# A change to a kernel

A Trainium2 kernel in Tile. Each change is traced through the code before it is run; then its result is given, and at the end why.

## The inputs

From the reference program:

~~~python
D_MODEL = 1024
BATCH = 1
SEQ = 128
DEPTH = 2
DEC_BATCH = 1
DEC_SEQ = 1024
PAST_LEN = 128
GRID_W = 64
F32 = jnp.float32
MLA_HEADS = 8
QK_NOPE = 64
QK_ROPE = 32
QK_HEAD = QK_NOPE + QK_ROPE
V_HEAD = 64
Q_RANK = 256
KV_RANK = 128
ROPE_THETA = 10000.0
Q_BLOCK = 128
SSD_HEADS = 4
SSD_HEAD_DIM = 64
SSD_INNER = SSD_HEADS * SSD_HEAD_DIM
SSD_GROUPS = 2
SSD_STATE = 64
SSD_CONV = 5
SSD_CHUNK = 128
CM_CH = 256
CM_WIDTH = 31
D_FF = -(-8 * D_MODEL // (3 * 256)) * 256
N_MOD = 6
MLA_IN = Q_RANK + KV_RANK + QK_ROPE
SSD_XBC = SSD_INNER + 2 * SSD_GROUPS * SSD_STATE
SSD_IN = SSD_INNER + SSD_XBC + 2 * SSD_HEADS
CM_IN = 2 * CM_CH
OFF_SSD = MLA_IN
OFF_CM = MLA_IN + SSD_IN
IN_WIDTH = OFF_CM + CM_IN
MIX_WIDTH = MLA_HEADS * V_HEAD + SSD_INNER + CM_CH
kernel_name = 'hybrid_mla_ssd_conformer_dit_step'
_first_inputs = setup_inputs
_narrow_inputs = setup_inputs
~~~

The reference program's inputs, by name, type and shape:

~~~text
x_prompt: float32 [1, 128, 1024]
x_sample: float32 [1, 1024, 1024]
c: float32 [1, 1024]
cache_ckv: float32 [1, 2, 128, 128]
cache_krope: float32 [1, 2, 128, 32]
state_ssd: float32 [1, 2, 2, 4, 64, 64]
c_ctx: float32 [1024]
w_ada: float32 [2, 1024, 6144]
b_ada: float32 [2, 6144]
g_mix: float32 [2, 1024]
w_in: float32 [2, 1024, 1704]
g_q: float32 [2, 256]
w_uq: float32 [2, 256, 768]
g_kv: float32 [2, 128]
w_ukv: float32 [2, 128, 1024]
ssd_conv_w: float32 [2, 5, 512]
ssd_conv_b: float32 [2, 512]
ssd_dt_bias: float32 [2, 2, 4]
ssd_a_log: float32 [2, 2, 4]
ssd_d: float32 [2, 2, 4]
ssd_norm_g: float32 [2, 256]
cm_conv_w: float32 [2, 31, 256]
cm_conv_b: float32 [2, 256]
cm_ln_g: float32 [2, 256]
cm_ln_b: float32 [2, 256]
w_out: float32 [2, 1024, 1024]
g_ffn: float32 [2, 1024]
w_gate: float32 [2, 1024, 2816]
w_up: float32 [2, 1024, 2816]
w_down: float32 [2, 2816, 1024]
g_final: float32 [1024]
~~~

## The kernel

This version passes the check below. Parts that the changes do not touch are left out, as marked.

~~~python
import math
import numpy as np
import concourse.bass as bass
import concourse.tile as tile
from concourse import mybir
F32 = mybir.dt.float32
F32R = mybir.dt.float32r
I32 = mybir.dt.int32
AF = mybir.ActivationFunctionType
ALU = mybir.AluOpType
AX = mybir.AxisListType
L = 2
D = 1024
KD = 8
TP = 128
TS = 1024
T = TP + TS
CH = 384
NC3 = 3
FF = 2816
NF = FF // 128
NH = 8
NPAIR = 4
SCALE = 96 ** -0.5
RSQRT_MAGIC = float(0x5F3759DF)
XP = 2
XW = TP + TS + 3 * XP
CPD = 15
CW = TP + TS + 3 * CPD
CO = CW - 2 * CPD
PAR = {}
# ... lines 32 to 36 left out
NPAR = _o
ROW = {"dtb": 0, "alog": 8, "dd": 16, "gq": 24, "gkv": 280}
NROW = 408
CST = {n: 128 * i for i, n in enumerate(("ident", "LE", "GE", "GT", "LT", "perm"))}
NCST = 6 * 128 + 2
NRT = 2 * 9 * 32
AHEAD = 2000
def segs(c):
    return [(0, TP, 0), (TP, CH, 1)] if c == 0 else [(0, CH, 1)]
def build(tc, nc, ap, dbg=None):
    V, S, G, PE, Q = nc.vector, nc.scalar, nc.gpsimd, nc.tensor, nc.sync
    PSUM = bass.MemoryType.PSUM
    def pool(name, side="left", space=None, bufs=1):
        kw = {"space": space} if space is not None else {"side": side, "reuse_waits": "tile"}
        return tc.alloc_tile_pool(name=name, bufs=bufs, **kw)
    def dump(name, t):
        if dbg and name in dbg:
            Q.dma_start(ap["dbg_" + name], t)
    ps = pool("ps", space=PSUM)
    dram = pool("dram", space=bass.MemoryType.DRAM)
    const = pool("const")
    sm = pool("sm")
    wp = pool("wp")
    hl_pool = pool("hl")
    def bank(tag):
        n = {"A": 5, "T": 2, "V": 1}[tag]
        return ps.tile([128, 512], F32, tag=tag, name="ps" + tag, bufs=n)
    def add_to(eng, out, a, b):
        eng.tensor_tensor(out, a, b, ALU.add)
    def lo_part(eng, out, x, hi):
        eng.tensor_tensor(out, x, hi.bitcast(F32), ALU.subtract)
    def copy(out, x):
        S.activation(out, x, AF.Copy)
    def load_w(src, eng=None):
        n = src.free_size() if not isinstance(src.free_size, int) else src.free_size
        st = wp.tile([128, 1024], F32, tag="ws", name="ws", bufs=3)
        Q.dma_start(st[:, :n], src)
        wh = wp.tile([128, 1024], F32R, tag="wh", name="wh", bufs=4)
        wl = wp.tile([128, 1024], F32R, tag="wl", name="wl", bufs=4)
        copy(wh[:, :n], st[:, :n])
        lo_part(eng or G, wl[:, :n], st[:, :n], wh[:, :n])
        return wh, wl
    def mm3(out, terms):
        n = len(terms)
        for i, (sh, sl, mh, ml) in enumerate(terms):
            PE.matmul(out, sh, mh, start=i == 0, stop=False)
            PE.matmul(out, sh, ml, start=False, stop=False)
            PE.matmul(out, sl, mh, start=False, stop=i == n - 1)
    def hl_tile(name, dt=F32R):
        return hl_pool.tile([128, KD * CH], dt, tag="hl", name=name, bufs=6)
    def hl_chunk(name):
        return hl_tile(name).rearrange("p (k t) -> p k t", k=KD)
    cst = const.tile([128, NCST], F32, name="cst")
    par = const.tile([128, NPAR], F32, name="par")
    rows = const.tile([128, NROW], F32, name="rows")
    rt = const.tile([128, 2, 9, 32], F32, name="rt")
    gtlt = const.tile([128, 256], F32R, name="gtlt")
    ones = const.tile([128, 128], F32, name="ones")
    cond = const.tile([128, KD, 32], F32, name="cond")
    modT = [const.tile([128, 48, 2], F32, name=f"mod{l}") for l in range(L)]
    amod = [const.tile([128, 2, KD, 2], F32, name=f"am{l}") for l in range(L)]
    cin = const.tile([128, KD, 2], F32, name="cin")
# ... lines 99 to 105 left out
    ident = cst[:, 0:128]
# ... lines 107 to 111 left out
    def P(name, i):
        return par[:, PAR[name] + i:PAR[name] + i + 1]
    def small(w, tag, bufs=2):
        return sm.tile([128, w], F32, tag=tag, name=tag, bufs=bufs)
    def rsqrt(v, w):
        y = small(w, "ry")
        t = small(w, "rt")
        V.tensor_scalar(y.bitcast(I32), v.bitcast(I32), -0.5, RSQRT_MAGIC, ALU.mult, ALU.add)
        for _ in range(3):
            V.scalar_tensor_tensor(t, y, -0.5, y, ALU.mult, ALU.mult)
            V.tensor_mul(t, t, v)
            V.scalar_tensor_tensor(y, t, 1.5, y, ALU.add, ALU.mult)
        return y
    def spread(r, dg):
        dg = dg.rearrange("p (a b) -> p a b", a=3)
        V.tensor_mul(dg, ident.unsqueeze(1).to_broadcast([128, 3, 128]),
                     r.unsqueeze(2).to_broadcast([128, 3, 128]))
        b = bank("A")
        PE.matmul(b[:, :CH], ones, dg.rearrange("p a b -> p (a b)"), start=True, stop=True)
        return b
    def ada(l, r, q, ahead=None):
        with tc.high_priority(offset=ahead):
            b = bank("A")
            for k in range(0, KD, 2):
                st = wp.tile([128, 1024], F32, tag="ws", name="ws", bufs=3)
                Q.dma_start(st, ap["w_ada"][l, r, q, k // 2])
                for kk in range(2):
                    for j in range(4):
                        o = 512 * kk + 128 * j
                        PE.matmul(b[32 * j:32 * j + 32, :128], cond[:, k + kk, :], st[:, o:o + 128],
                                  start=k + kk == 0, stop=k + kk == KD - 1)
            m = sm.tile([128, 128], F32, tag="ms", name="ms", bufs=1)
            copy(m, b[:, :128])
            b = bank("T")
            PE.transpose(b[:, :128], m, ident)
            src = b[:, :128].rearrange("p (j c) -> p j c", j=4)[:, :, 0:2]
            bias = par[:, PAR["b_ada"] + 48 * l + 16 * r:PAR["b_ada"] + 48 * l + 16 * r + 16]
            bias = bias.rearrange("p (j q) -> p j q", j=4)[:, :, q].unsqueeze(2).to_broadcast([128, 4, 2])
            dst = modT[l][:, 16 * r:16 * r + 16, :].rearrange("p (j q) c -> p j q c", j=4)[:, :, q]
            V.tensor_add(dst, src, bias)
            for which, rr, base, nm in ((0, 0, 8, "g_mix"), (1, 2, 32, "g_ffn")):
                if r == rr and q == 3:
                    g = par[:, PAR[nm] + 8 * l:PAR[nm] + 8 * l + 8].unsqueeze(2).to_broadcast([128, KD, 2])
                    V.scalar_tensor_tensor(amod[l][:, which], modT[l][:, base:base + 8, :], 1.0, g,
                                           ALU.add, ALU.mult)
    def adas(l, rounds):
        for r in rounds:
            for q in range(4):
                ada(l, r, q, AHEAD)
                yield
    def drain(g):
        for _ in g:
            pass
    def ntile(p):
        return p.tile([128, CH], F32, tag="n", name="n", bufs=6)
    def norm_r(x, p):
        acc = [ntile(p), ntile(p)]
        for k in range(KD):
            sq = acc[k] if k < 2 else ntile(p)
            S.activation(sq, x[:, k, :], AF.Square)
            if k >= 2:
                add_to((G, V)[k % 2], acc[k % 2], sq, acc[k % 2])
        b = bank("T")
        for t in range(3):
            for i in range(2):
                PE.matmul(b[:, t:t + 1], acc[i][:, 128 * t:128 * t + 128], ones[:, 0:1], start=i == 0, stop=i == 1)
        v = small(3, "nv")
        V.tensor_scalar(v, b[:, 0:3], 1.0 / D, 1e-6, ALU.mult, ALU.add)
        rb = spread(rsqrt(v, 3), ntile(p))
        rs = ntile(p)
        copy(rs, rb[:, :CH])
        return rb, rs
    def norm_mod(x, c, l, which, p):
        rb, rs = norm_r(x, p)
        sh = 0 if which == 0 else 24
        hh, hl = hl_chunk("hh"), hl_chunk("hl")
        for k in range(KD):
# ... lines 189 to 191 left out
            for a, b, s in segs(c):
                av = amod[l][:, which, k, s:s + 1]
                sv = modT[l][:, sh + k, s:s + 1]
                if k % 2:
                    S.activation(hh[:, k, a:b], u[:, a:b], AF.Identity, bias=sv, scale=av)
                    V.tensor_scalar(u[:, a:b], u[:, a:b], av, sv, ALU.mult, ALU.add)
                    V.tensor_sub(hl[:, k, a:b], u[:, a:b], hh[:, k, a:b].bitcast(F32))
                else:
                    V.scalar_tensor_tensor(u[:, a:b], x[:, k, a:b], av, rb[:, a:b], ALU.mult, ALU.mult)
                    S.activation(hh[:, k, a:b], u[:, a:b], AF.Identity, bias=sv)
                    V.scalar_tensor_tensor(hl[:, k, a:b], u[:, a:b], sv, hh[:, k, a:b].bitcast(F32),
                                           ALU.add, ALU.subtract)
        return hh, hl
    xp = pool("x", side="right")
    np_ = pool("nrm")
    X = []
    for c in range(NC3):
        x = xp.tile([128, KD, CH], F32, tag=f"x{c}", name=f"x{c}")
        X.append(x)
    Q.dma_start(X[0], ap["xT"][:, 0])
    for q in range(4):
        ada(0, 0, q, 0)
    for c in (1, 2):
        Q.dma_start(X[c], ap["xT"][:, c])
    Q.dma_start(rt, ap["rt"])
    xs_dram = dram.tile([128, NC3, KD, CH], F32, name="xsave")
    H = [norm_mod(X[c], c, 0, 0, np_) for c in range(NC3)]
    for l in range(L):
        Q.dma_start(rows, ap["rows"][l].partition_broadcast(128))
        z_dram = dram.tile([128, 9, 256], F32, name=f"z{l}")
        m_dram = dram.tile([128, NC3, KD, CH], F32, name=f"mixed{l}")
        np_.release()
        xp.release()
        def h_terms(c, w):
            hh, hl = H[c]
            return [(w[0][:, 128 * k:128 * k + 128], w[1][:, 128 * k:128 * k + 128], hh[:, k], hl[:, k])
                    for k in range(KD)]
        r4 = pool("r4")
        def r4t(name):
            return r4.tile([128, CW], F32, tag="r4", name=name, bufs=5)
        w1p = pool("w1p")
        def tmp(w, tag, bufs, dt=F32):
            return w1p.tile([128, w], dt, tag=tag, name=tag, bufs=bufs)
        gw = [load_w(ap["w_fm"][l, 4 + m], (V, G)[m % 2]) for m in range(4)]
        xc = [r4t(f"raw{m}") for m in range(4)]
        for m in range(4):
            for a in (0, XP + TP, XW - XP):
                V.memset(xc[m][:, a:a + XP], 0.0)
        for c in range(NC3):
            for m in range(4):
                b0 = bank("A")
                mm3(b0[:, :CH], h_terms(c, gw[m]))
                for a, b, s in segs(c):
                    o = 384 * c + XP * (s + 1)
                    copy(xc[m][:, o + a:o + b], b0[:, a:b])
        nx = XW - 2 * XP
        for m in range(4):
            wx = 20 * l + 5 * m
            r2 = r4t("xt")
            V.tensor_scalar(r2[:, :nx], xc[m][:, 0:nx], P("xw", wx), P("xb", 4 * l + m), ALU.mult, ALU.add)
            for t in range(1, 5):
                V.scalar_tensor_tensor(r2[:, :nx], xc[m][:, t:t + nx], P("xw", wx + t), r2[:, :nx], ALU.mult, ALU.add)
            S.activation(xc[m][:, :nx], r2[:, :nx], AF.Silu)
        def xcol(t):
            return 128 * t + (XP if t else 0)
        NZ = 264
        wz = [load_w(ap[n][l]) for n in ("w_za", "w_zb", "w_zc")]
        dtr = sm.tile([128, 2, 9, 4], F32, tag="dtr", name="dtr", bufs=1)
        dtb = rows[:, 0:8].rearrange("p (d h) -> p d h", d=2)
        for t in range(9):
            b0 = bank("A")
            hh, hl = H[t // 3]
            o = 128 * (t % 3)
            mm3(b0[:, :NZ], [(hh[:, k, o:o + 128], hl[:, k, o:o + 128],
                              wz[k // 3][0][:, NZ * (k % 3):NZ * (k % 3) + NZ],
                              wz[k // 3][1][:, NZ * (k % 3):NZ * (k % 3) + NZ]) for k in range(KD)])
            zs = tmp(256, "y", 2)
            S.activation(zs, b0[:, :256], AF.Silu)
            Q.dma_start(z_dram[:, t], zs)
            V.tensor_add(dtr[:, :, t, :], b0[:, 256:264].rearrange("p (d h) -> p d h", d=2), dtb)
        def st_(name, w=72, dt=F32):
            return w1p.tile([128, w], dt, name=name)
        x0 = dtr.rearrange("p d c h -> p (d c h)")
        ax, e1, q1, s2, dt = st_("ax"), st_("e1"), st_("q1"), st_("s2"), st_("dt")
        V.scalar_tensor_tensor(ax, x0, -1.0, x0, ALU.mult, ALU.max)
        S.activation(e1, ax, AF.Exp, scale=-1.0)
        V.tensor_scalar_add(ax, e1, 2.0)
        V.reciprocal(ax, ax)
        V.tensor_mul(e1, e1, ax)
        V.tensor_mul(s2, e1, e1)
# ... lines 282 to 290 left out
        def v4(x):
            return x.rearrange("p (d c h) -> p d c h", d=2, c=9)
# ... lines 293 to 296 left out
        b0, b1 = bank("T"), bank("T")
# ... lines 298 to 310 left out
        xst = w1p.tile([128, 9, 256], F32, name="xst")
        Hin = w1p.tile([128, 9, 2, 128], F32, name="Hin")
# ... lines 313 to 350 left out
        for c in range(9):
# ... lines 352 to 361 left out
            for d in range(2):
# ... lines 363 to 368 left out
                E = tmp(512, "E", 2).rearrange("p (h t) -> p h t", h=4)
# ... lines 370 to 413 left out
        glu = [r4t(f"glu{j}") for j in range(2)]
# ... lines 415 to 478 left out
                def half(x, i):
                    return x.rearrange("p t (a h i) -> p t a h i", a=2, h=2)[:, :, :, i, :]
# ... lines 481 to 493 left out
        at = pool("at")
# ... lines 495 to 507 left out
        KT = []
# ... lines 509 to 514 left out
        vt = {}
        def prep_v(r):
            vv = hl_tile("vv", F32)[:, :2560].rearrange("p (t n) -> p t n", t=10)
            for t in range(10):
                b0 = bank("A")
                mm3(b0[:, :256], [(ckh[:, 128 * t:128 * t + 128], ckl[:, 128 * t:128 * t + 128],
                                   wkv[0][:, 512 + 256 * r:768 + 256 * r], wkv[1][:, 512 + 256 * r:768 + 256 * r])])
                copy(vv[:, t], b0[:, :256])
            vt[r] = vv
        def prep_r(r):
            q_ = at.tile([128, T], F32, tag="qr", name="qr", bufs=1)
            for c in range(NC3):
# ... lines 527 to 529 left out
                qw = at.tile([128, CH], F32, tag="qw", name="qw", bufs=1)
                tb = at.tile([128, 2, CH], F32, tag="tb", name="tb", bufs=1)
# ... lines 532 to 539 left out
        def prep_k(i):
            for a, b in ((0, 512), (512, 1024), (1024, 1280)):
                b0 = bank("A")
                mm3(b0[:, :b - a], [(wkv[0][:, 128 * i:128 * i + 128], wkv[1][:, 128 * i:128 * i + 128], ckh[:, a:b], ckl[:, a:b])])
                for j in range(2):
                    p0, p1 = 64 * j, 64 * j + 64
                    copy(KT[j][p0:p1, 0, a:b], b0[p0:p1, :b - a])
                    V.tensor_sub(KT[j][p0:p1, 1, a:b], b0[p0:p1, :b - a], KT[j][p0:p1, 0, a:b].bitcast(F32))
        def prep_q(i, c):
            b0 = bank("A")
            mm3(b0[:, :CH], [(wq[0][:, 512 * k + 128 * i:512 * k + 128 * i + 128], wq[1][:, 512 * k + 128 * i:512 * k + 128 * i + 128],
                              qch[:, k, CH * c:CH * c + CH], qcl[:, k, CH * c:CH * c + CH]) for k in range(2)])
            out = []
            for j in range(2):
                q = at.tile([128, 2, CH], F32R, tag=f"q{j}", name=f"q{j}", bufs=2)
                p0, p1 = 64 * j, 64 * j + 64
                copy(q[p0:p1, 0], b0[p0:p1, :CH])
                V.tensor_sub(q[p0:p1, 1], b0[p0:p1, :CH], q[p0:p1, 0].bitcast(F32))
                p0, p1 = 64 - 64 * j, 128 - 64 * j
                src = qr[i // 2][p0:p1, CH * c:CH * c + CH]
                mk = msk[p0:p1, i % 2:i % 2 + 1]
                S.activation(q[p0:p1, 0], src, AF.Copy, scale=mk)
                V.scalar_tensor_tensor(q[p0:p1, 1], src, mk, q[p0:p1, 0].bitcast(F32), ALU.mult, ALU.subtract)
                out.append(q)
            return out
        def scores(q, t):
            o = 128 * (t % 3)
            blocks = [(0, 128)] if t == 0 else [(128 + CH * b, CH) for b in range(3)]
            n = len(blocks)
            sl = small(8, "sl", 3)
            prs = []
            for j in range(2):
                pr = at.tile([128, T], F32, tag="P", name="P", bufs=4)
                mx = small(4, "mx", 3)
                bs = []
                for b, (k0, w) in enumerate(blocks):
                    b0 = bank("A")
                    bs.append(b0)
                    mm3(b0[:, :w], [(q[j][:, 0, o:o + 128], q[j][:, 1, o:o + 128], KT[j][:, 0, k0:k0 + w], KT[j][:, 1, k0:k0 + w])])
                    V.reduce_max(mx[:, b:b + 1], b0[:, :w], axis=AX.X)
                if n > 1:
                    V.reduce_max(mx[:, 3:4], mx[:, 0:3], axis=AX.X)
                V.tensor_scalar_mul(mx[:, 3:4], mx[:, 3:4] if n > 1 else mx[:, 0:1], -SCALE)
                for b, (k0, w) in enumerate(blocks):
                    S.activation(pr[:, CH * b:CH * b + w], bs[b][:, :w], AF.Exp, bias=mx[:, 3:4], scale=SCALE,
                                 accum_out=sl[:, 3 * j + b:3 * j + b + 1])
                prs.append(pr)
            lv = sl[:, 0:6].rearrange("p (j b) -> p j b", j=2)
            if n > 1:
                V.reduce_sum(sl[:, 6:8], lv, axis=AX.X)
                V.reciprocal(sl[:, 6:8], sl[:, 6:8])
            else:
                V.reciprocal(sl[:, 6:8], lv[:, :, 0])
            return prs, sl
        def attend(i, t, prs, sl, mo):
            vv = vt[i // 2]
            kts = [0] if t == 0 else list(range(1, 10))
            ob = bank("V")
            for a in range(0, len(kts), 2):
                grp = kts[a:a + 2]
                tb = bank("T")
                for u in range(len(grp)):
                    for j in range(2):
                        PE.transpose(tb[:, 256 * u + 128 * j:256 * u + 128 * j + 128],
                                     prs[j][:, 128 * (a + u):128 * (a + u) + 128], ident)
                pt = at.tile([128, 512], F32, tag="pt", name="pt", bufs=3)
                w = 256 * len(grp)
                if a % 4:
                    V.tensor_copy(pt[:, :w], tb[:, :w])
                else:
                    copy(pt[:, :w], tb[:, :w])
                for u, kt in enumerate(grp):
                    for j in range(2):
                        h = 2 * (i % 2) + j
                        PE.matmul(ob[64 * j:64 * j + 64, :128], vv[:, kt, 64 * h:64 * h + 64],
                                  pt[:, 256 * u + 128 * j:256 * u + 128 * j + 128],
                                  start=kt == kts[0], stop=kt == kts[-1])
            dl = at.tile([128, 2, 128], F32, tag="dl", name="dl", bufs=2)
            V.tensor_tensor(dl, ident.unsqueeze(1).to_broadcast([128, 2, 128]),
                            sl[:, 6:8].unsqueeze(2).to_broadcast([128, 2, 128]), ALU.mult)
            rb = bank("T")
            for j in range(2):
                PE.matmul(rb[64 * j:64 * j + 64, :128], ones[:, 0:64], dl[:, j], start=True, stop=True)
            rs = at.tile([128, 128], F32, tag="rs", name="rs", bufs=2)
            copy(rs, rb[:, :128])
            V.tensor_mul(mo[:, 128 * (t % 3):128 * (t % 3) + 128], ob[:, :128], rs)
            if t % 3 == 2:
                Q.dma_start(m_dram[:, t // 3, i], mo)
        acc = [None, None]
        def conv_taps(j):
            w0 = 62 * l + 31 * j
            acc[j] = r4t(f"acc{j}")
            if j == 0:
                V.tensor_scalar(acc[j][:, :CO], glu[j][:, 0:CO], P("cw", w0), P("cb", 2 * l + j), ALU.mult, ALU.add)
            else:
                G.tensor_scalar(acc[j][:, :CO], glu[j][:, 0:CO], P("cw", w0), P("cb", 2 * l + j), ALU.mult, ALU.add)
                ct = r4t("ct")
            yield
            for t in range(1, 31):
                if j == 0:
                    V.scalar_tensor_tensor(acc[j][:, :CO], glu[j][:, t:t + CO], P("cw", w0 + t), acc[j][:, :CO],
                                           ALU.mult, ALU.add)
                else:
                    G.tensor_scalar(ct[:, :CO], glu[j][:, t:t + CO], P("cw", w0 + t), 1.0, ALU.mult, ALU.mult)
                    add_to(G, acc[j][:, :CO], ct[:, :CO], acc[j][:, :CO])
                yield
        def conv_norm(c):
            sg_ = [(a, b, 384 * c + CPD * s) for a, b, s in segs(c)]
            b0 = bank("A")
            for a, b, o in sg_:
                for j in range(2):
                    PE.matmul(b0[:, a:b], ones, acc[j][:, o + a:o + b], start=j == 0, stop=j == 1)
            cen = at.tile([128, 2, CH], F32, tag="tb", name="cen", bufs=1)
            for a, b, o in sg_:
                for j in range(2):
                    V.scalar_tensor_tensor(cen[:, j, a:b], b0[:, a:b], -1.0 / 256, acc[j][:, o + a:o + b],
                                           ALU.mult, ALU.add)
            sq = at.tile([128, CH], F32, tag="qw", name="lsq", bufs=1)
            b0 = bank("T")
            for j in range(2):
                S.activation(sq, cen[:, j], AF.Square)
                for t in range(3):
                    PE.matmul(b0[:, 4 * t + j:4 * t + j + 1], sq[:, 128 * t:128 * t + 128], ones[:, 0:1], start=True, stop=True)
            v = small(3, "nv")
            V.reduce_sum(v, b0[:, 0:12].rearrange("p (t j) -> p t j", t=3)[:, :, 0:2], axis=AX.X)
            V.tensor_scalar(v, v, 1.0 / 256, 1e-5, ALU.mult, ALU.add)
            dg = at.tile([128, CH], F32, tag="qw", name="dg", bufs=1)
            rb = spread(rsqrt(v, 3), dg)
            for j in range(2):
                V.scalar_tensor_tensor(cen[:, j], cen[:, j], P("lg", 2 * l + j), rb[:, :CH], ALU.mult, ALU.mult)
                S.activation(cen[:, j], cen[:, j], AF.Silu, bias=P("lb", 2 * l + j))
            Q.dma_start(m_dram[:, c, 6:8], cen)
        taps = [conv_taps(0), conv_taps(1)]
        ag = adas(0, (1, 2) if l == 0 else ())
        todo = []
        def flush():
            while todo:
                attend(*todo.pop(0))
        qs = {}
        prep_v(0)
        for i in range(NPAIR):
            prep_k(i)
            if i % 2 == 0:
                prep_r(i // 2)
            qs[i, 0] = prep_q(i, 0)
            for c in range(NC3):
                mo = at.tile([128, CH], F32, tag="mo", name="mo", bufs=2)
                for t in range(3 * c, 3 * c + 3):
                    prs, sl = scores(qs[i, c], t)
                    flush()
                    if i == 2 and t == 0:
                        prep_v(1)
                    todo.append((i, t, prs, sl, mo))
                    if t == 3 * c and c + 1 < NC3:
                        qs[i, c + 1] = prep_q(i, c + 1)
                    if i and t % 3 == 0:
                        next(ag, None)
                    for _ in range(2):
                        next(taps[0], None)
                        next(taps[1], None)
            if i == 2:
                for c in range(NC3):
                    conv_norm(c)
        flush()
        at.release()
        r4.release()
        xp = pool("x", side="right")
        np_ = pool("nrm")
        mp = pool("mp")
        MX = []
        for c in range(NC3):
            mf = mp.tile([128, KD, CH], F32, tag="mf", name="mf", bufs=2)
            for a, b in ((4, 8), (0, 2), (2, 4)):
                Q.dma_start(mf[:, a:b], m_dram[:, c, a:b])
            mh, ml = hl_chunk("mh"), hl_chunk("ml")
            for k in (4, 5, 6, 7, 0, 1, 2, 3):
                copy(mh[:, k], mf[:, k])
                lo_part((V, G)[k % 2], ml[:, k], mf[:, k], mh[:, k])
            MX.append((mh, ml))
        X = []
        for c in range(NC3):
            x = xp.tile([128, KD, CH], F32, tag=f"x{c}", name=f"x{c}")
            Q.dma_start(x, ap["xT"][:, c] if l == 0 else xs_dram[:, c])
            X.append(x)
        def wo_group(m, w, c):
            mh, ml = MX[c]
            b0 = bank("A")
            mm3(b0[:, :CH], [(w[0][:, 128 * k:128 * k + 128], w[1][:, 128 * k:128 * k + 128], mh[:, k], ml[:, k])
                             for k in (4, 5, 6, 7, 0, 1, 2, 3)])
            for a, b, s in segs(c):
                V.scalar_tensor_tensor(X[c][:, m, a:b], b0[:, a:b], modT[l][:, 16 + m, s:s + 1], X[c][:, m, a:b],
                                       ALU.mult, ALU.add)
        for m in range(4):
            w = load_w(ap["w_out"][l, m])
            for c in range(NC3):
                wo_group(m, w, c)
        wo = [load_w(ap["w_out"][l, m]) for m in range(4, 8)]
        H = []
        for c in range(NC3):
            for m in range(4, 8):
                wo_group(m, wo[m - 4], c)
            H.append(norm_mod(X[c], c, l, 1, np_))
        mp.release()
        fp = pool("fp")
        fts = {}
        def gate_up(f):
            wg = load_w(ap["w_gate"][l, f])
            wu = load_w(ap["w_up"][l, f])
            fh = fp.tile([128, T], F32R, tag="fh", name="fh", bufs=3)
            fl = fp.tile([128, T], F32R, tag="fl", name="fl", bufs=3)
            for c in range(NC3):
                pg, pu = bank("A"), bank("A")
                mm3(pg[:, :CH], h_terms(c, wg))
                mm3(pu[:, :CH], h_terms(c, wu))
                sg = fp.tile([128, CH], F32, tag="fs", name="fs", bufs=2)
                S.activation(sg, pg[:, :CH], AF.Silu)
                V.tensor_mul(sg, sg, pu[:, :CH])
                sl = slice(CH * c, CH * c + CH)
                copy(fh[:, sl], sg)
                V.tensor_sub(fl[:, sl], sg, fh[:, sl].bitcast(F32))
            fts[f] = (fh, fl)
# ... lines 761 to 775 left out
        count = [0]
        def down(bl, last):
            ws = [load_w(ap["w_down"][l, 2 * bl + i]) for i in range(2)]
            def group(m, c):
                count[0] += 1
                b0 = bank(("T", "A")[count[0] % 2])
                mm3(b0[:, :CH], [(ws[i][0][:, 128 * m:128 * m + 128], ws[i][1][:, 128 * m:128 * m + 128],
                                  fts[2 * bl + i][0][:, CH * c:CH * c + CH], fts[2 * bl + i][1][:, CH * c:CH * c + CH])
                                 for i in range(2)])
                for a, b, s in segs(c):
                    V.scalar_tensor_tensor(X[c][:, m, a:b], b0[:, a:b], modT[l][:, 40 + m, s:s + 1], X[c][:, m, a:b],
                                           ALU.mult, ALU.add)
            if last:
                for c in range(NC3):
                    for m in range(KD):
                        group(m, c)
                    finish(c)
            else:
                for m in range(KD):
                    for c in range(NC3):
                        group(m, c)
        ag = adas(l + 1, range(3) if l + 1 < L else ())
        gate_up(0)
        gate_up(1)
        for bl in range(NF // 2):
            if 2 * bl + 2 < NF:
                gate_up(2 * bl + 2)
                next(ag, None)
            down(bl, bl == NF // 2 - 1)
            if 2 * bl + 3 < NF:
                gate_up(2 * bl + 3)
                next(ag, None)
            if bl == NF // 2 - 2:
                drain(ag)
        fp.release()
        H = nextH
    np_.release()
    xp.release()
    hl_pool.release()
    wp.release()
    sm.release()
    const.release()
    dram.release()
    ps.release()
def rope_tables():
    t = np.arange(TS)
# ... lines 822 to 832 left out
def layouts(i):
    f = {k: np.asarray(v) for k, v in i.items()}
    A = np.ascontiguousarray
# ... lines 836 to 864 left out
    def pp(a):
        return a.reshape(-1, 128).T
# ... lines 867 to 883 left out
    fmt = np.stack([np.tile(cos.T, (4, 1)), np.tile(sin.T, (4, 1))], axis=1)
    o["rf"] = A(fmt.reshape(128, 2, NC3, CH).transpose(0, 2, 1, 3))
    return o
OUTS = {"yT": (128, NC3, KD, CH), "new_ckv": (L, 128, 128), "new_krope": (L, 128, 32), "new_ssd": (L, 128, 256)}
def results(r):
    y = np.asarray(r["yT"]).transpose(1, 3, 2, 0).reshape(T, D)
    ssd = np.asarray(r["new_ssd"]).reshape(L, 2, 64, 2, 2, 64).transpose(0, 3, 1, 4, 5, 2).reshape(1, L, 2, 4, 64, 64)
    A = np.ascontiguousarray
    return (A(y[None, :TP]), A(y[None, TP:]), np.asarray(r["new_ckv"])[None], np.asarray(r["new_krope"])[None], A(ssd))
def kernel(**inputs):
    import concourse.bacc as bacc
    from concourse.bass_utils import run_bass_kernel_spmd
    arrays = layouts(inputs)
    nc = bacc.Bacc("TRN2", target_bir_lowering=False, num_devices=1)
    ap = {n: nc.dram_tensor(n, a.shape, mybir.dt.from_np(a.dtype), kind="ExternalInput").ap() for n, a in arrays.items()}
    for n, s in OUTS.items():
        ap[n] = nc.dram_tensor(n, s, F32, kind="ExternalOutput").ap()
    with tile.TileContext(nc) as tc:
        build(tc, nc, ap)
    r = run_bass_kernel_spmd(nc, [arrays], core_ids=[0])
    return results(r.results[0])
~~~

## The check

Each version is built for the chip and then run in the instruction-level simulator with its race detector on. The run must end, and the outputs must be finite and agree with the reference within bounds. A version can fail by a data race, a semaphore race, a deadlock, NaN or inf, wrong values, a read of memory that it has not written, or a refusal by the build. The simulator fills memory that was never written with NaN and refuses most reads of bytes that still belong to an earlier tile. Tile gives a tile its slot at its first write; tiles of one tag take their slots in the order in which the code first writes them, while other ready work may be reordered; a deadlock over slots is found when the kernel is built. The race detector takes semaphore waits and drains, with what follows from them, as order. Queue order serves between TensorE's matmuls and transposes, except in the row-tile case below; on another engine it does not order a compute instruction's write after an earlier compute instruction's read, whatever the distance. It also counts as data races, when nothing orders them, two engines on one PSUM bank and 32-partition quadrant, reads included; two matmuls from different row tiles of one tiling mode into one bank and quadrant; and two Pool instructions in which different Q7 cores both read or both write the same 16 partitions, the cores being counted from each operand's start partition. A wait on an engine's compute instruction covers its earlier compute instructions. Most reads of SBUF or PSUM bytes last written under another tensor's name are refused, padding included.

## Change 1, to the kernel above

~~~diff
--- before.py
+++ after.py
@@ -1,4 +1,4 @@
-import math
+from itertools import chain as chain_
 import numpy as np
 import concourse.bass as bass
 import concourse.tile as tile
@@ -67,12 +67,16 @@
         eng.tensor_tensor(out, x, hi.bitcast(F32), ALU.subtract)
     def copy(out, x):
         S.activation(out, x, AF.Copy)
-    def load_w(src, eng=None):
+    def load_w(src, eng=None, pool_=None, name=""):
         n = src.free_size() if not isinstance(src.free_size, int) else src.free_size
         st = wp.tile([128, 1024], F32, tag="ws", name="ws", bufs=3)
         Q.dma_start(st[:, :n], src)
-        wh = wp.tile([128, 1024], F32R, tag="wh", name="wh", bufs=4)
-        wl = wp.tile([128, 1024], F32R, tag="wl", name="wl", bufs=4)
+        if pool_ is None:
+            wh = wp.tile([128, 1024], F32R, tag="wh", name="wh", bufs=4)
+            wl = wp.tile([128, 1024], F32R, tag="wl", name="wl", bufs=4)
+        else:
+            wh = pool_.tile([128, n], F32R, name="wh" + name)
+            wl = pool_.tile([128, n], F32R, name="wl" + name)
         copy(wh[:, :n], st[:, :n])
         lo_part(eng or G, wl[:, :n], st[:, :n], wh[:, :n])
         return wh, wl
@@ -131,17 +135,20 @@
         return b
     def ada(l, r, q, ahead=None):
         with tc.high_priority(offset=ahead):
-            b = bank("A")
+            m = sm.tile([128, 128], F32, tag="ms", name="ms", bufs=2)
             for k in range(0, KD, 2):
                 st = wp.tile([128, 1024], F32, tag="ws", name="ws", bufs=3)
                 Q.dma_start(st, ap["w_ada"][l, r, q, k // 2])
+                b = bank("A")
                 for kk in range(2):
                     for j in range(4):
                         o = 512 * kk + 128 * j
                         PE.matmul(b[32 * j:32 * j + 32, :128], cond[:, k + kk, :], st[:, o:o + 128],
-                                  start=k + kk == 0, stop=k + kk == KD - 1)
-            m = sm.tile([128, 128], F32, tag="ms", name="ms", bufs=1)
-            copy(m, b[:, :128])
+                                  start=kk == 0, stop=kk == 1)
+                if k:
+                    add_to(V, m, b[:, :128], m)
+                else:
+                    copy(m, b[:, :128])
             b = bank("T")
             PE.transpose(b[:, :128], m, ident)
             src = b[:, :128].rearrange("p (j c) -> p j c", j=4)[:, :, 0:2]
@@ -170,7 +177,7 @@
             sq = acc[k] if k < 2 else ntile(p)
             S.activation(sq, x[:, k, :], AF.Square)
             if k >= 2:
-                add_to((G, V)[k % 2], acc[k % 2], sq, acc[k % 2])
+                add_to(V, acc[k % 2], sq, acc[k % 2])
         b = bank("T")
         for t in range(3):
             for i in range(2):
@@ -202,12 +209,18 @@
                     V.scalar_tensor_tensor(hl[:, k, a:b], u[:, a:b], sv, hh[:, k, a:b].bitcast(F32),
                                            ALU.add, ALU.subtract)
         return hh, hl
-    xp = pool("x", side="right")
-    np_ = pool("nrm")
-    X = []
-    for c in range(NC3):
-        x = xp.tile([128, KD, CH], F32, tag=f"x{c}", name=f"x{c}")
-        X.append(x)
+    def x_pools():
+        ps_ = [pool("nrm", side="right")]
+        X = [None] * NC3
+        for c in (2, 1, 0):
+            ps_.append(pool(f"x{c}", side="right"))
+            X[c] = ps_[-1].tile([128, KD, CH], F32, name=f"x{c}")
+        return X, ps_
+    def release(ps_):
+        for p in reversed(ps_):
+            p.release()
+    X, xps = x_pools()
+    np_ = xps[0]
     Q.dma_start(X[0], ap["xT"][:, 0])
     for q in range(4):
         ada(0, 0, q, 0)
@@ -220,8 +233,7 @@
         Q.dma_start(rows, ap["rows"][l].partition_broadcast(128))
         z_dram = dram.tile([128, 9, 256], F32, name=f"z{l}")
         m_dram = dram.tile([128, NC3, KD, CH], F32, name=f"mixed{l}")
-        np_.release()
-        xp.release()
+        release(xps)
         def h_terms(c, w):
             hh, hl = H[c]
             return [(w[0][:, 128 * k:128 * k + 128], w[1][:, 128 * k:128 * k + 128], hh[:, k], hl[:, k])
@@ -229,14 +241,17 @@
         r4 = pool("r4")
         def r4t(name):
             return r4.tile([128, CW], F32, tag="r4", name=name, bufs=5)
-        w1p = pool("w1p")
-        def tmp(w, tag, bufs, dt=F32):
-            return w1p.tile([128, w], dt, tag=tag, name=tag, bufs=bufs)
+        w0p = pool("w0p")
+        NZ = 264
+        nx = XW - 2 * XP
         gw = [load_w(ap["w_fm"][l, 4 + m], (V, G)[m % 2]) for m in range(4)]
+        wz = [load_w(ap[n][l], pool_=w0p, name=n) for n in ("w_za", "w_zb", "w_zc")]
         xc = [r4t(f"raw{m}") for m in range(4)]
         for m in range(4):
             for a in (0, XP + TP, XW - XP):
                 V.memset(xc[m][:, a:a + XP], 0.0)
+        dtr = sm.tile([128, 2, 9, 4], F32, tag="dtr", name="dtr", bufs=1)
+        dtb = rows[:, 0:8].rearrange("p (d h) -> p d h", d=2)
         for c in range(NC3):
             for m in range(4):
                 b0 = bank("A")
@@ -244,31 +259,32 @@
                 for a, b, s in segs(c):
                     o = 384 * c + XP * (s + 1)
                     copy(xc[m][:, o + a:o + b], b0[:, a:b])
-        nx = XW - 2 * XP
-        for m in range(4):
-            wx = 20 * l + 5 * m
-            r2 = r4t("xt")
-            V.tensor_scalar(r2[:, :nx], xc[m][:, 0:nx], P("xw", wx), P("xb", 4 * l + m), ALU.mult, ALU.add)
-            for t in range(1, 5):
-                V.scalar_tensor_tensor(r2[:, :nx], xc[m][:, t:t + nx], P("xw", wx + t), r2[:, :nx], ALU.mult, ALU.add)
-            S.activation(xc[m][:, :nx], r2[:, :nx], AF.Silu)
+            hh, hl = H[c]
+            for t in range(3 * c, 3 * c + 3):
+                b0 = bank("A")
+                o = 128 * (t % 3)
+                mm3(b0[:, :NZ], [(hh[:, k, o:o + 128], hl[:, k, o:o + 128],
+                                  wz[k // 3][0][:, NZ * (k % 3):NZ * (k % 3) + NZ],
+                                  wz[k // 3][1][:, NZ * (k % 3):NZ * (k % 3) + NZ]) for k in range(KD)])
+                zs = w0p.tile([128, 256], F32, tag="zs", name="zs", bufs=2)
+                S.activation(zs, b0[:, :256], AF.Silu)
+                Q.dma_start(z_dram[:, t], zs)
+                V.tensor_add(dtr[:, :, t, :], b0[:, 256:264].rearrange("p (d h) -> p d h", d=2), dtb)
+            a, b = CH * c, CH * c + CH if c + 1 < NC3 else nx
+            for m in range(4):
+                wx = 20 * l + 5 * m
+                r2 = w0p.tile([128, CH + XP], F32, tag="xt", name="xt", bufs=2)
+                V.tensor_scalar(r2[:, :b - a], xc[m][:, a:b], P("xw", wx), P("xb", 4 * l + m), ALU.mult, ALU.add)
+                for t in range(1, 5):
+                    V.scalar_tensor_tensor(r2[:, :b - a], xc[m][:, a + t:b + t], P("xw", wx + t), r2[:, :b - a],
+                                           ALU.mult, ALU.add)
+                S.activation(xc[m][:, a:b], r2[:, :b - a], AF.Silu)
+        w0p.release()
+        w1p = pool("w1p")
+        def tmp(w, tag, bufs, dt=F32):
+            return w1p.tile([128, w], dt, tag=tag, name=tag, bufs=bufs)
         def xcol(t):
             return 128 * t + (XP if t else 0)
-        NZ = 264
-        wz = [load_w(ap[n][l]) for n in ("w_za", "w_zb", "w_zc")]
-        dtr = sm.tile([128, 2, 9, 4], F32, tag="dtr", name="dtr", bufs=1)
-        dtb = rows[:, 0:8].rearrange("p (d h) -> p d h", d=2)
-        for t in range(9):
-            b0 = bank("A")
-            hh, hl = H[t // 3]
-            o = 128 * (t % 3)
-            mm3(b0[:, :NZ], [(hh[:, k, o:o + 128], hl[:, k, o:o + 128],
-                              wz[k // 3][0][:, NZ * (k % 3):NZ * (k % 3) + NZ],
-                              wz[k // 3][1][:, NZ * (k % 3):NZ * (k % 3) + NZ]) for k in range(KD)])
-            zs = tmp(256, "y", 2)
-            S.activation(zs, b0[:, :256], AF.Silu)
-            Q.dma_start(z_dram[:, t], zs)
-            V.tensor_add(dtr[:, :, t, :], b0[:, 256:264].rearrange("p (d h) -> p d h", d=2), dtb)
         def st_(name, w=72, dt=F32):
             return w1p.tile([128, w], dt, name=name)
         x0 = dtr.rearrange("p d c h -> p (d c h)")
@@ -562,20 +578,23 @@
                 V.scalar_tensor_tensor(q[p0:p1, 1], src, mk, q[p0:p1, 0].bitcast(F32), ALU.mult, ALU.subtract)
                 out.append(q)
             return out
-        def scores(q, t):
-            o = 128 * (t % 3)
-            blocks = [(0, 128)] if t == 0 else [(128 + CH * b, CH) for b in range(3)]
-            n = len(blocks)
-            sl = small(8, "sl", 3)
-            prs = []
-            for j in range(2):
+        class Tile_:
+            def __init__(self, i, t, q, mo):
+                self.i, self.t, self.q, self.mo = i, t, q, mo
+                self.sl = small(8, "sl", 3)
+                self.prs = []
+            def scores(self, j):
+                t, q, sl = self.t, self.q[j], self.sl
+                o = 128 * (t % 3)
+                blocks = [(0, 128)] if t == 0 else [(128 + CH * b, CH) for b in range(3)]
+                n = len(blocks)
                 pr = at.tile([128, T], F32, tag="P", name="P", bufs=4)
                 mx = small(4, "mx", 3)
                 bs = []
                 for b, (k0, w) in enumerate(blocks):
                     b0 = bank("A")
                     bs.append(b0)
-                    mm3(b0[:, :w], [(q[j][:, 0, o:o + 128], q[j][:, 1, o:o + 128], KT[j][:, 0, k0:k0 + w], KT[j][:, 1, k0:k0 + w])])
+                    mm3(b0[:, :w], [(q[:, 0, o:o + 128], q[:, 1, o:o + 128], KT[j][:, 0, k0:k0 + w], KT[j][:, 1, k0:k0 + w])])
                     V.reduce_max(mx[:, b:b + 1], b0[:, :w], axis=AX.X)
                 if n > 1:
                     V.reduce_max(mx[:, 3:4], mx[:, 0:3], axis=AX.X)
@@ -583,66 +602,63 @@
                 for b, (k0, w) in enumerate(blocks):
                     S.activation(pr[:, CH * b:CH * b + w], bs[b][:, :w], AF.Exp, bias=mx[:, 3:4], scale=SCALE,
                                  accum_out=sl[:, 3 * j + b:3 * j + b + 1])
-                prs.append(pr)
-            lv = sl[:, 0:6].rearrange("p (j b) -> p j b", j=2)
-            if n > 1:
-                V.reduce_sum(sl[:, 6:8], lv, axis=AX.X)
-                V.reciprocal(sl[:, 6:8], sl[:, 6:8])
-            else:
-                V.reciprocal(sl[:, 6:8], lv[:, :, 0])
-            return prs, sl
-        def attend(i, t, prs, sl, mo):
-            vv = vt[i // 2]
-            kts = [0] if t == 0 else list(range(1, 10))
-            ob = bank("V")
-            for a in range(0, len(kts), 2):
-                grp = kts[a:a + 2]
-                tb = bank("T")
-                for u in range(len(grp)):
-                    for j in range(2):
-                        PE.transpose(tb[:, 256 * u + 128 * j:256 * u + 128 * j + 128],
-                                     prs[j][:, 128 * (a + u):128 * (a + u) + 128], ident)
-                pt = at.tile([128, 512], F32, tag="pt", name="pt", bufs=3)
-                w = 256 * len(grp)
-                if a % 4:
-                    V.tensor_copy(pt[:, :w], tb[:, :w])
-                else:
-                    copy(pt[:, :w], tb[:, :w])
-                for u, kt in enumerate(grp):
-                    for j in range(2):
-                        h = 2 * (i % 2) + j
-                        PE.matmul(ob[64 * j:64 * j + 64, :128], vv[:, kt, 64 * h:64 * h + 64],
-                                  pt[:, 256 * u + 128 * j:256 * u + 128 * j + 128],
-                                  start=kt == kts[0], stop=kt == kts[-1])
-            dl = at.tile([128, 2, 128], F32, tag="dl", name="dl", bufs=2)
-            V.tensor_tensor(dl, ident.unsqueeze(1).to_broadcast([128, 2, 128]),
-                            sl[:, 6:8].unsqueeze(2).to_broadcast([128, 2, 128]), ALU.mult)
-            rb = bank("T")
+                self.prs.append(pr)
+                if j == 1:
+                    lv = sl[:, 0:6].rearrange("p (j b) -> p j b", j=2)
+                    if n > 1:
+                        V.reduce_sum(sl[:, 6:8], lv, axis=AX.X)
+                        V.reciprocal(sl[:, 6:8], sl[:, 6:8])
+                    else:
+                        V.reciprocal(sl[:, 6:8], lv[:, :, 0])
+            def attend(self):
+                i, t, prs, sl, mo = self.i, self.t, self.prs, self.sl, self.mo
+                vv = vt[i // 2]
+                kts = [0] if t == 0 else list(range(1, 10))
+                ob = bank("V")
+                for a in range(0, len(kts), 2):
+                    grp = kts[a:a + 2]
+                    tb = bank("T")
+                    for u in range(len(grp)):
+                        for j in range(2):
+                            PE.transpose(tb[:, 256 * u + 128 * j:256 * u + 128 * j + 128],
+                                         prs[j][:, 128 * (a + u):128 * (a + u) + 128], ident)
+                    pt = at.tile([128, 512], F32, tag="pt", name="pt", bufs=3)
+                    w = 256 * len(grp)
+                    if a % 4:
+                        V.tensor_copy(pt[:, :w], tb[:, :w])
+                    else:
+                        copy(pt[:, :w], tb[:, :w])
+                    for u, kt in enumerate(grp):
+                        for j in range(2):
+                            h = 2 * (i % 2) + j
+                            PE.matmul(ob[64 * j:64 * j + 64, :128], vv[:, kt, 64 * h:64 * h + 64],
+                                      pt[:, 256 * u + 128 * j:256 * u + 128 * j + 128],
+                                      start=kt == kts[0], stop=kt == kts[-1])
+                    if a == 4:
+                        yield
+                dl = at.tile([128, 2, 128], F32, tag="dl", name="dl", bufs=2)
+                V.tensor_tensor(dl, ident.unsqueeze(1).to_broadcast([128, 2, 128]),
+                                sl[:, 6:8].unsqueeze(2).to_broadcast([128, 2, 128]), ALU.mult)
+                rb = bank("T")
+                for j in range(2):
+                    PE.matmul(rb[64 * j:64 * j + 64, :128], ones[:, 0:64], dl[:, j], start=True, stop=True)
+                rs = at.tile([128, 128], F32, tag="rs", name="rs", bufs=2)
+                copy(rs, rb[:, :128])
+                V.tensor_mul(mo[:, 128 * (t % 3):128 * (t % 3) + 128], ob[:, :128], rs)
+                if t % 3 == 2:
+                    Q.dma_start(m_dram[:, t // 3, i], mo)
+        acc = [None, None]
+        def conv_taps():
+            ct = r4t("ct")
             for j in range(2):
-                PE.matmul(rb[64 * j:64 * j + 64, :128], ones[:, 0:64], dl[:, j], start=True, stop=True)
-            rs = at.tile([128, 128], F32, tag="rs", name="rs", bufs=2)
-            copy(rs, rb[:, :128])
-            V.tensor_mul(mo[:, 128 * (t % 3):128 * (t % 3) + 128], ob[:, :128], rs)
-            if t % 3 == 2:
-                Q.dma_start(m_dram[:, t // 3, i], mo)
-        acc = [None, None]
-        def conv_taps(j):
-            w0 = 62 * l + 31 * j
-            acc[j] = r4t(f"acc{j}")
-            if j == 0:
-                V.tensor_scalar(acc[j][:, :CO], glu[j][:, 0:CO], P("cw", w0), P("cb", 2 * l + j), ALU.mult, ALU.add)
-            else:
+                w0 = 62 * l + 31 * j
+                acc[j] = r4t(f"acc{j}")
                 G.tensor_scalar(acc[j][:, :CO], glu[j][:, 0:CO], P("cw", w0), P("cb", 2 * l + j), ALU.mult, ALU.add)
-                ct = r4t("ct")
-            yield
-            for t in range(1, 31):
-                if j == 0:
-                    V.scalar_tensor_tensor(acc[j][:, :CO], glu[j][:, t:t + CO], P("cw", w0 + t), acc[j][:, :CO],
-                                           ALU.mult, ALU.add)
-                else:
+                yield
+                for t in range(1, 31):
                     G.tensor_scalar(ct[:, :CO], glu[j][:, t:t + CO], P("cw", w0 + t), 1.0, ALU.mult, ALU.mult)
                     add_to(G, acc[j][:, :CO], ct[:, :CO], acc[j][:, :CO])
-                yield
+                    yield
         def conv_norm(c):
             sg_ = [(a, b, 384 * c + CPD * s) for a, b, s in segs(c)]
             b0 = bank("A")
@@ -669,12 +685,9 @@
                 V.scalar_tensor_tensor(cen[:, j], cen[:, j], P("lg", 2 * l + j), rb[:, :CH], ALU.mult, ALU.mult)
                 S.activation(cen[:, j], cen[:, j], AF.Silu, bias=P("lb", 2 * l + j))
             Q.dma_start(m_dram[:, c, 6:8], cen)
-        taps = [conv_taps(0), conv_taps(1)]
-        ag = adas(0, (1, 2) if l == 0 else ())
-        todo = []
-        def flush():
-            while todo:
-                attend(*todo.pop(0))
+        taps = conv_taps()
+        ag = chain_(adas(0, (1, 2)), adas(1, range(3))) if l == 0 else iter(())
+        prev = None
         qs = {}
         prep_v(0)
         for i in range(NPAIR):
@@ -685,26 +698,28 @@
             for c in range(NC3):
                 mo = at.tile([128, CH], F32, tag="mo", name="mo", bufs=2)
                 for t in range(3 * c, 3 * c + 3):
-                    prs, sl = scores(qs[i, c], t)
-                    flush()
+                    cur = Tile_(i, t, qs[i, c], mo)
+                    cur.scores(0)
+                    if prev:
+                        next(prev, None)
+                    cur.scores(1)
+                    drain(prev or ())
                     if i == 2 and t == 0:
                         prep_v(1)
-                    todo.append((i, t, prs, sl, mo))
+                    prev = cur.attend()
                     if t == 3 * c and c + 1 < NC3:
                         qs[i, c + 1] = prep_q(i, c + 1)
-                    if i and t % 3 == 0:
+                    if t % 5 != 4:
                         next(ag, None)
                     for _ in range(2):
-                        next(taps[0], None)
-                        next(taps[1], None)
-            if i == 2:
-                for c in range(NC3):
-                    conv_norm(c)
-        flush()
+                        next(taps, None)
+                    if i == 3 and t in (4, 5, 6):
+                        conv_norm(t - 4)
+        drain(prev)
         at.release()
         r4.release()
-        xp = pool("x", side="right")
-        np_ = pool("nrm")
+        X, xps = x_pools()
+        np_ = xps[0]
         mp = pool("mp")
         MX = []
         for c in range(NC3):
@@ -716,11 +731,8 @@
                 copy(mh[:, k], mf[:, k])
                 lo_part((V, G)[k % 2], ml[:, k], mf[:, k], mh[:, k])
             MX.append((mh, ml))
-        X = []
         for c in range(NC3):
-            x = xp.tile([128, KD, CH], F32, tag=f"x{c}", name=f"x{c}")
-            Q.dma_start(x, ap["xT"][:, c] if l == 0 else xs_dram[:, c])
-            X.append(x)
+            Q.dma_start(X[c], ap["xT"][:, c] if l == 0 else xs_dram[:, c])
         def wo_group(m, w, c):
             mh, ml = MX[c]
             b0 = bank("A")
@@ -729,10 +741,10 @@
             for a, b, s in segs(c):
                 V.scalar_tensor_tensor(X[c][:, m, a:b], b0[:, a:b], modT[l][:, 16 + m, s:s + 1], X[c][:, m, a:b],
                                        ALU.mult, ALU.add)
-        for m in range(4):
-            w = load_w(ap["w_out"][l, m])
-            for c in range(NC3):
-                wo_group(m, w, c)
+        wo = [load_w(ap["w_out"][l, m]) for m in range(4)]
+        for c in range(NC3):
+            for m in range(4):
+                wo_group(m, wo[m], c)
         wo = [load_w(ap["w_out"][l, m]) for m in range(4, 8)]
         H = []
         for c in range(NC3):
@@ -794,23 +806,17 @@
                 for m in range(KD):
                     for c in range(NC3):
                         group(m, c)
-        ag = adas(l + 1, range(3) if l + 1 < L else ())
         gate_up(0)
         gate_up(1)
         for bl in range(NF // 2):
             if 2 * bl + 2 < NF:
                 gate_up(2 * bl + 2)
-                next(ag, None)
             down(bl, bl == NF // 2 - 1)
             if 2 * bl + 3 < NF:
                 gate_up(2 * bl + 3)
-                next(ag, None)
-            if bl == NF // 2 - 2:
-                drain(ag)
         fp.release()
         H = nextH
-    np_.release()
-    xp.release()
+    release(xps)
     hl_pool.release()
     wp.release()
     sm.release()
@@ -898,7 +904,7 @@
     ap = {n: nc.dram_tensor(n, a.shape, mybir.dt.from_np(a.dtype), kind="ExternalInput").ap() for n, a in arrays.items()}
     for n, s in OUTS.items():
         ap[n] = nc.dram_tensor(n, s, F32, kind="ExternalOutput").ap()
-    with tile.TileContext(nc) as tc:
+    with tile.TileContext(nc, schedule_with_timeline_sim=True) as tc:
         build(tc, nc, ap)
     r = run_bass_kernel_spmd(nc, [arrays], core_ids=[0])
     return results(r.results[0])
~~~

### Trace

1. The hunks in order.
 - `import math` becomes the `chain_` import.
 - `load_w` gains `pool_` and `name`.
 - `ada` uses four "A" banks, summed into `m` ("ms", bufs=2).
 - `norm_r` adds on V only.
 - `x_pools` stacks nrm, x2, x1, x0 on the right.
 - `w0p` holds the z weights, `zs` and a chunked `xt`. The conv, dt and z work is now done per chunk `c`.
 - `Tile_` splits scores by head, and `attend` becomes a generator.
 - `conv_taps` becomes one generator on G, and `conv_norm` moves to i == 3.
 - All `adas` run in layer 0's attention.
 - `wo_group` runs c-outer over four held weights.
 - `TileContext` gets `schedule_with_timeline_sim=True`.

2. Names. Does anything still need `math`? The printed lines use `96 ** -0.5` and never `math.`; the left-out lines cannot be judged. The new `TileContext` keyword is also unseen builder behaviour. Nothing printed speaks against either.

3. `ada` accumulation. For k=0 a fresh bank gets kk=0 with start and kk=1 with stop, at partitions 32j..32j+31 for j=0..3. The Trainium skill's PSUM page says `first_mm` clears bits over the bank times the quadrants written, so do the four groups clear one another? Each j owns one quadrant, so they do not. k=2, 4 and 6 repeat this in other banks. At k=0 `copy(m, ...)` writes all of m; then `add_to(V, m, b[:, :128], m)` reads one PSUM and one SBUF input, which VectorE may do. The result is the sum over 8 k blocks, as before. All matmuls use K=128, so there are no differing row tiles.

4. `ada` slots. Each of the four "A" banks is consumed by its copy or add before the next is needed, and "ws" has three slots drained by the matmuls. `next(ag)` is called after both `scores` and the drain of `prev`, so no group is left half traced around it.

5. Right-hand pools. `ps_` is [nrm, x2, x1, x0], and `release` goes x0, x1, x2, nrm, which is stack order. `mp` and `fp` sit on the left and are released independently. `np_ = xps[0]` is set in both places, and the final `release(xps)` frees the last set once.

6. Space. In the `fp` phase: nrm 6·1536 = 9216, x 36864, fp 2·3·4608 + 2·1536 = 30720, wp 12288 + 32768 = 45056, hl 73728. These sum to 195584. Printed const tiles are 3080+1632+2304+1024+512+1024+768+256+64 = 10664, plus `par`, whose visible fields are about 320 words, 1280 bytes. sm is about 1.7 KB including the second "ms" slot. The total is near 209.2 KB against about 212.8 KB, with some const lines left out. The only growth in this phase is 512 bytes. `w0p` holds 2·(792+792+528)·4 = 16896, zs 2048, xt 2·386·4 = 3088, together 22032. It is gone before `w1p`, whose `xst` and `Hin` alone take 18432, and x and nrm are already released then. No overflow is shown.

7. Chunked causal conv. Does chunk 0 read columns not yet written? It reads up to 384+4 = 388. At c=0 the copies write 2..130 and, with o=4, 132..388; the memsets give 0..2 and 130..132. Every byte is present. Chunk 1 reads 384..772, and its copy writes 388..772. Chunk 2 has b = nx = 1154 and reads 768..1158: the copy covers 772..1156 and the memset 1156..1158. Its width 386 equals CH + XP.

8. In-place Silu. Chunk 0 overwrites columns 0..384 of `xc`. Chunk 1's taps start at `a + 0` = 384, so no raw value is lost. Within one chunk the activation reads `r2`, which depends on all five taps, and that puts the write after the reads through a tracked dependency.

9. z weights. `wz` has k//3 in 0..2 and at most NZ·3 = 792 columns, the last holding 528, loaded at exactly n columns. Names "whw_za" and so on are distinct. `gw` holds the four "wh" slots while `wz` sits in its own pool, so no slot is waited for in a circle. `dtr` is written for all t = 0..8 before `x0` reads it. `zs` feeds a tracked DMA; `w0p` space is reused with tile waits.

10. r4 slots. First writes run raw0..3, glu0, glu1, then acc0, ct, acc1. After the raw tiles at most five are live: glu0, glu1, acc0, ct, acc1, equal to bufs=5. `ct` is requested before acc0 but written after it, and that only changes the slot order.

11. Tap count. The generator has 62 steps. i=0..2 run 54; at i=3, t=3 the total is 54+8 = 62. `conv_norm(0)` at t=4 comes after them, and c=1, 2 follow at t=5, 6. Both accumulators are finished. Each G tap is SBUF only, every operand starts at partition 0, so each core keeps its own 16 partitions.

12. Attention, first trips. i=0, t=0: `prev` is None, and `drain(prev or ())` is a no-op. At t=1 `next(prev, None)` runs t=0's attend whole, as `kts=[0]` never reaches a == 4. At t=2 the attend of t=1 does groups a=0, 2, 4 and yields; then `scores(1)` runs, then a=6, 8 and the normalisation. While it is suspended, `ob` holds the single "V" bank and scores touch only "A". "T" banks have been consumed into `pt`. The accumulating group in `ob` meets no other start flag.

13. "P" has 4 slots: prev's two and cur's two. The fifth `pr` waits for the oldest tile, whose attend was traced in full before it. Both heads' exps have filled `prs` before attend starts. `sl[:, 6:8]` is written at j == 1, before attend's end reads it. "sl" and "mx" with three slots are enough.

14. Pair changes. At i=2, t=0 the drain finishes (1, 8) with `vt[0]`, then `prep_v(1)`; the attend of (2, 0) looks up `vt[1]` on its first `next`, later. The `prep_k` overwrite of KT does not touch prs. `mo` is stored at t%3 == 2 inside attend, before its slot is taken a third time. The final `drain(prev)` precedes `at.release()`.

15. Modulation supply. `t % 5 != 4` excludes only t=4, giving 8 calls per i, 32 against 8+12 = 20 steps. So modT[0] rounds 1 and 2 precede `wo_group`, and layer 1's tables precede its use. modT[1] has no other writer in layer 0.

16. Output projection. Four `wo` weights fill the four "wh" slots, and the next four loads wait on groups already traced. Each X[c] row m is written once per m. `norm_r` on V computes the same sums; conv_norm's "tb" and "qw" reuse comes after the last `prep_r` at i=2.

17. Weighing. No certain or schedule-dependent fault was found. The riskiest new access is the in-place chunked conv; `xc[m][:, a + t:b + t]` with `a` at the previous chunk's end, and the copy reaching exactly 388 and 772, closes it. What remains is unseen: the scheduler option, left-out const sizes and any left-out use of `math`. The forecast is a pass.

Verdict before the run: it passes the check (chance of passing: 84 in 100).

### Result

The version passed the check.

## Why change 1 passed

A near version deadlocked:

~~~text
DeadlockException: Deadlock detected!
Tile glu1_2159 (needed by I-2163, InstMemset from kernel.py::433) is waiting for a slot of tag 'r4' of pool 'r4' (bufs=5); all of that tag's slots are held by glu0_2158, raw0_660, raw1_661, raw2_662, raw3_663.
Tile wh_650 (needed by I-652, InstActivation from kernel.py::69) is waiting for a slot of tag 'wh' (without tag= or offset=, a tile's tag is its name) of pool 'w0p' (bufs=1); all of that tag's slots are held by wh_644.
[cut]
~~~

From that version to this one:

~~~diff
--- before.py
+++ after.py
@@ -68,5 +68,5 @@
     def copy(out, x):
         S.activation(out, x, AF.Copy)
-    def load_w(src, eng=None, pool_=None):
+    def load_w(src, eng=None, pool_=None, name=""):
         n = src.free_size() if not isinstance(src.free_size, int) else src.free_size
         st = wp.tile([128, 1024], F32, tag="ws", name="ws", bufs=3)
@@ -76,6 +76,6 @@
             wl = wp.tile([128, 1024], F32R, tag="wl", name="wl", bufs=4)
         else:
-            wh = pool_.tile([128, n], F32R, name="wh")
-            wl = pool_.tile([128, n], F32R, name="wl")
+            wh = pool_.tile([128, n], F32R, name="wh" + name)
+            wl = pool_.tile([128, n], F32R, name="wl" + name)
         copy(wh[:, :n], st[:, :n])
         lo_part(eng or G, wl[:, :n], st[:, :n], wh[:, :n])
@@ -246,5 +246,5 @@
         nx = XW - 2 * XP
         gw = [load_w(ap["w_fm"][l, 4 + m], (V, G)[m % 2]) for m in range(4)]
-        wz = [load_w(ap[n][l], pool_=w0p) for n in ("w_za", "w_zb", "w_zc")]
+        wz = [load_w(ap[n][l], pool_=w0p, name=n) for n in ("w_za", "w_zb", "w_zc")]
         xc = [r4t(f"raw{m}") for m in range(4)]
         for m in range(4):
~~~

The easiest place to break is the storage of the three z weights. `load_w` is called three times for `wz`, and all three pairs stay live: every `t` in the chunk loop reads `wz[k // 3]` for k = 0..7, so the last trip, t = 8, still needs all of them. Tile gives tiles without a tag or an offset their name as tag, as the message says. `w0p` comes from `pool(...)` with `bufs=1`, and the weight tiles pass no `bufs` of their own, so each distinct name among them owns one slot.

In this version `name="wh" + name` and `name="wl" + name`, fed by `name=n`, give three tags for the high parts and three for the low parts, one live tile each.

The near version used `name="wh"` for all three. Its message shows `wh_650` waiting for the single slot of tag `wh` in `w0p`, held by `wh_644`. The second weight could not be written until the first was released, and the first is released only after its last matmuls at t = 8, whose "A" bank waits behind earlier groups that also need the second. The entry for `glu1_2159`, waiting behind `glu0` and `raw0` to `raw3`, is likely a consequence: the raw tiles cannot be released while the z work ahead is stuck. The deciding rule comes from the message and the pool code. The deadlock was found while building, so nothing reached a chip.

The trace in hindsight. The forecast was right. Step 9 decided it: it noted that `names "whw_za" and so on are distinct` and that `wz` has its own pool. It did not say that a shared name in a pool with `bufs=1` would deadlock, though the distinct names are the right reason. One label is false: step 7 calls the conv causal, but `xcol` and the two zero columns on each side show that each output takes two columns before and two after its own. Its column counts are right. The recount agrees: 62 tap steps against 54 + 8 calls, 32 calls for 20 `adas` steps, 22032 bytes in `w0p`, chunk reads to 388 and 772. Steps 2 and 6 rested partly on what is not printed: the behaviour of the new `TileContext` option, uses of `math` in left-out lines, and the `par` size. The pass settles those for the build and the simulator only.

To carry over. When a helper that allocates tiles without a tag, an offset or `bufs` of their own in a `bufs=1` pool is called several times and its results stay live together, check that each call gives the tiles a distinct name, because the name is the slot tag.
